# A change to a kernel

A Trainium2 kernel in raw Bass. Each change is traced through the code before it is run; then its result is given, and at the end why.

## The inputs

From the reference program:

~~~python
D_MODEL = 1024
BATCH = 1
SEQ = 128
DEPTH = 2
DEC_BATCH = 1
DEC_SEQ = 512
PAST_LEN = 256
GRID_W = 64
Q_BLOCK = 128
ROPE_THETA = 10000.0
EPS = 1e-6
N_MOD = 6
HEAD_DIM = 64
MIX_W = D_MODEL
MLA_HEADS = 6
MLA_NOPE = 32
MLA_ROPE = 32
MLA_V = 64
KV_RANK = 128
GQA_HEADS = 6
GQA_KV_HEADS = 2
GQA_GROUP = GQA_HEADS // GQA_KV_HEADS
DIFF_HEADS = 4
DIFF_QK = 32
DIFF_V = 64
MLA_W = MLA_HEADS * MLA_V
GQA_W = GQA_HEADS * HEAD_DIM
DIFF_W = DIFF_HEADS * DIFF_V
IN_SIZES = (MLA_HEADS * (MLA_NOPE + MLA_ROPE), KV_RANK, MLA_ROPE,
            GQA_HEADS * HEAD_DIM, GQA_KV_HEADS * HEAD_DIM, GQA_KV_HEADS * HEAD_DIM,
            DIFF_HEADS * 2 * DIFF_QK, DIFF_HEADS * 2 * DIFF_QK, DIFF_HEADS * DIFF_V)
IN_COLS = sum(IN_SIZES)
N_GROUPS = 4
EXPERTS_PER_GROUP = 4
N_EXPERTS = N_GROUPS * EXPERTS_PER_GROUP
TOP_K = 2
D_FF_EXPERT = 256
kernel_name = 'hybrid_diffusion_prefix_trunk_step'
~~~

The reference program's inputs, by name, type and shape:

~~~text
x_prompt: float32 [1, 128, 1024]
x_sample: float32 [1, 512, 1024]
c: float32 [1, 1024]
cache_mla_ckv: float32 [1, 2, 256, 128]
cache_mla_krope: float32 [1, 2, 256, 32]
cache_gqa_k: float32 [1, 2, 256, 2, 64]
cache_gqa_v: float32 [1, 2, 256, 2, 64]
cache_diff_k: float32 [1, 2, 256, 4, 2, 32]
cache_diff_v: float32 [1, 2, 256, 4, 64]
c_ctx: float32 [1024]
norm1_g: float32 [2, 1024]
norm2_g: float32 [2, 1024]
w_mod: float32 [2, 1024, 6144]
b_mod: float32 [2, 6144]
w_in: float32 [2, 1024, 1952]
mla_kv_norm_g: float32 [2, 128]
mla_w_uk: float32 [2, 128, 6, 32]
mla_w_uv: float32 [2, 128, 6, 64]
gqa_q_norm_g: float32 [2, 64]
gqa_k_norm_g: float32 [2, 64]
diff_lambda: float32 [2, 4, 32]
diff_norm_g: float32 [2, 64]
w_out: float32 [2, 1024, 1024]
moe_w_group: float32 [2, 1024, 4]
moe_b_group: float32 [2, 4]
moe_w_router: float32 [2, 1024, 16]
moe_b_router: float32 [2, 16]
moe_w_gate: float32 [2, 16, 1024, 256]
moe_w_up: float32 [2, 16, 1024, 256]
moe_w_down: float32 [2, 16, 256, 1024]
final_norm_g: float32 [1024]
~~~

## The kernel

This version passes the check below. Parts that the changes do not touch are left out, as marked.

~~~python
from contextlib import ExitStack, nullcontext
import numpy as np
import concourse.bass as bass
from concourse import mybir
F32 = mybir.dt.float32
I32 = mybir.dt.int32
ALU = mybir.AluOpType
ACT = mybir.ActivationFunctionType
AX = mybir.AxisListType
P = 128
D = 1024
KC = D // P
DEPTH = 2
T_CTX, T_LAT, PAST = 128, 512, 256
NT = (T_CTX + T_LAT) // P
# ... lines 16 to 20 left out
FF = 256
NE, NGRP, EPG = 16, 4, 4
BLK = [(0, 512), (512, 928), (928, 1440), (1440, 1952)]
N_PAIR = 2 * NT * P
N_ET = (N_PAIR + NE * (P - 1)) // P
N_SLOT = N_ET * P
MIN_ET = -(-N_PAIR // P)
# ... lines 28 to 42 left out
    if h < HM:
        return h * 64
    if h < HM + HG:
        j, g = divmod(h - HM, GKV)
        return 384 + (g * GJ + j) * 64
    return 768 + ((h - HM - HG) // 2) * 64
MAPS_OF_BLOCK = [[h for h in range(N_UNIT) if score_map(h)[0] == b] for b in range(8)]
WO_COLS = [(0, 384), (384, 768), (768, 1024)]
RING = 4
N_MOD = 12
MOD_MID = 6
def ring_uses():
    uses = [("mod", 0, j) for j in range(N_MOD)]
    for l in range(DEPTH):
        uses += [("in", l, b) for b in range(len(BLK))]
        uses += [("out", l, b) for b in range(len(WO_COLS))]
        if l + 1 < DEPTH:
            uses += [("mod", l + 1, j) for j in range(MOD_MID)]
        uses += [("moe", l, i) for i in range(N_ET)]
        if l + 1 < DEPTH:
            uses += [("mod", l + 1, j) for j in range(MOD_MID, N_MOD)]
# ... lines 64 to 71 stand in the diff
    mod_rows = scratch("mod_rows", (DEPTH, 2, 6 * D))
    h_rows = scratch("h_rows", (NT * P, D))
    slot_token = scratch("slot_token", (N_SLOT, 1), I32)
    y_rows = scratch("y_rows", (N_SLOT, D))
    ctx = ExitStack()
    with ctx:
        def sb(name, cols, dt=F32):
            return ctx.enter_context(nc.sbuf_tensor(name, [P, cols], dt))
        def sem(name):
            return ctx.enter_context(nc.semaphore(name))
        x = sb("x", NT * D)
        hT_region = sb("hT_region", KC * NT * P)
        ring = sb("ring", RING * 4096)
        arena = sb("arena", 6 * KEYS + NU * 768 + NT * D)
        qz = sb("qz", 12 * P)
        work = sb("work", 3072)
        k_tok = sb("k_tok", 2 * 640)
        ckvT = sb("ckvT", P)
        ident = sb("ident", P)
        ones = sb("ones", P)
        tri = sb("tri", P)
# ... lines 93 to 121 left out
        ps = ctx.enter_context(nc.psum_tensor("ps", [P, 8, 512], F32))
        x_t = [x[:, t * D:(t + 1) * D] for t in range(NT)]
        hT = hT_region[:].rearrange("p (c n) -> p c n", c=KC)
        slot = [ring[:, s * 4096:(s + 1) * 4096] for s in range(RING)]
# ... lines 126 to 136 left out
        y_out = [arena[:, 13312 + 1024 * s:13312 + 1024 * (s + 1)] for s in range(2)]
        hg = [hT_region[:, 1024 * s:1024 * (s + 1)] for s in range(2)]
        hgT = [hT_region[:, 2048 + 1024 * s:2048 + 1024 * (s + 1)].rearrange("p (c n) -> p c n", c=KC)
# ... lines 140 to 151 left out
        sig = [work[:, 256 * s:256 * (s + 1)] for s in range(2)]
        hid = [work[:, 512 + 256 * s:512 + 256 * (s + 1)] for s in range(2)]
        hidT = [work[:, 1024 + 256 * s:1024 + 256 * (s + 1)].rearrange("p (c n) -> p c n", c=2)
                for s in range(2)]
        pair_q = [[qz[:, (2 * s + i) * P:(2 * s + i + 1) * P] for i in range(2)] for s in range(2)]
        quad_q = [[qz[:, (4 + 4 * s + i) * P:(5 + 4 * s + i) * P] for i in range(4)] for s in range(2)]
        ss1, rs1 = small[:, 0:5], small[:, 5:10]
        ss9, rs9 = small[:, 10:19], small[:, 20:29]
        inv9 = small[:, 30:39]
        mx = small[:, 40:42]
        negm = small[:, 42:44]
        sums = small[:, 44:84]
        rec = small[:, 84:86]
        lam4 = small[:, 86:90]
        lam = small[:, 90:91]
        ss4, rs4 = small[:, 92:96], small[:, 96:100]
        dsc = small[:, 100:101]
        ss2, rs2 = small[:, 104:109], small[:, 109:114]
        ssf, rsf = small[:, 114:119], small[:, 119:124]
        k_view = [k_tok[:, 640 * s:640 * (s + 1)] for s in range(2)]
        def mod_row(j):
            q, k = divmod(j % 8, 2)
            return modrow[32 * q:32 * q + 2, k * 512:(k + 1) * 512]
# ... lines 175 to 181 stand in the diff
        s_modbias = sem("s_modbias")
        s_rowout = [sem(f"s_rowout{s}") for s in range(3)]
        s_modcol = sem("s_modcol")
        s_ctxout = sem("s_ctxout")
        s_gate1 = sem("s_gate1")
        s_bcast = sem("s_bcast")
        s_hout = sem("s_hout")
        s_scatter = sem("s_scatter")
        s_idx = sem("s_idx")
        s_hg = [[sem(f"s_hg{l}_{s}") for s in range(2)] for l in range(DEPTH)]
        s_yout = [[sem(f"s_yout{l}_{s}") for s in range(2)] for l in range(DEPTH)]
        s_yin = [sem(f"s_yin{s}") for s in range(2)]
        s_fill = sem("s_fill")
        s_final = sem("s_final")
        c_const = sem("c_const")
        c_cond = sem("c_cond")
        c_e = sem("c_e")
        x_ready = sem("x_ready")
        mod_done = sem("mod_done")
        mod_evac = sem("mod_evac")
# ... lines 202 to 207 left out
        z_done = sem("z_done")
# ... lines 209 to 230 left out
        lam_e = sem("lam_e")
        ss4_ready = sem("ss4_ready")
        rs4_ready = sem("rs4_ready")
        o_ready = sem("o_ready")
        oT_done = sem("oT_done")
        oT_evac_d = sem("oT_evac_d")
        oT_evac_a = sem("oT_evac_a")
        wo_done = sem("wo_done")
        xo_done = sem("xo_done")
        ss2_ready = sem("ss2_ready")
        rs2_ready = sem("rs2_ready")
        h2_ready = sem("h2_ready")
        h2T_done = sem("h2T_done")
        h2T_evac_d = sem("h2T_evac_d")
        h2T_evac_a = sem("h2T_evac_a")
        rt_done = sem("rt_done")
        lg_ready = sem("lg_ready")
        r_sub = sem("r_sub")
        r_exp = sem("r_exp")
        r_mask = sem("r_mask")
# ... lines 251 to 267 stand in the diff
        N_Q = NT * 8
        N_S = NT * N_UNIT
        N_S5 = (NT - 1) * N_UNIT
        block = ctx.enter_context(nc.Block())
        def row_b(v, n, parts=P):
            return v.unsqueeze(0).to_broadcast([parts, n])
        def key_norm_rows(pool, l, t, rsqrt):
            pool.wait_ge(ss9_ready, l * NT + t + 1)
            rsqrt(rs9, ss9, 9).then_inc(rs9_ready, 1)
            if t == 0:
                pool.wait_ge(k_ready, l * NT + 1)
                pool.wait_ge(z_used_a, l * 3 * NT + 3)
                kb = k_view[0]
                for dst, src in (
                        (o["new_mla_ckv"][0, l], kb[:, 0:128]),
                        (o["new_mla_krope"][0, l], kb[:, 160:192]),
                        (o["new_gqa_k"][0, l].rearrange("s g n -> s (g n)"), kb[:, 256:384]),
                        (o["new_diff_k"][0, l].rearrange("s h k n -> s (h k n)"), kb[:, 384:640]),
                        (o["new_gqa_v"][0, l].rearrange("s g n -> s (g n)"), V[:, 2, 384:512]),
                        (o["new_diff_v"][0, l].rearrange("s h n -> s (h n)"), V[:, 2, 512:768])):
# ... lines 288 to 297 stand in the diff
        tiles_used = {}
        def load_tiles_used(eng, l):
            eng.wait_ge(experts_ready, l + 1)
# ... lines 301 to 312 stand in the diff
            RT[0] += n
            return v
        def v3(v, n):
            return v.rearrange("p (t n) -> p t n", n=n)
        def v4(v):
            return v.rearrange("p (t g e) -> p t g e", t=NT, g=NGRP)
        r_gm, r_gs, r_gex, r_gtop = rt(5), rt(20), rt(20), rt(5)
        r_t1, r_t2, r_t3, r_og = rt(20), rt(20), rt(5), rt(20)
        r_sel, r_es, r_m1, r_m2, r_o1, r_o2 = rt(80), rt(20), rt(5), rt(5), rt(20), rt(20)
        r_es2, r_d, r_ex2, r_den = rt(20), rt(5), rt(5), rt(5)
        r_O1, r_O2, r_M = rt(80), rt(80), rt(80)
        r_cn, r_rank, r_big, r_add = rt(80), rt(80), rt(400), rt(80)
        r_c, r_nt, r_incl, r_excl = rt(16), rt(16), rt(16), rt(16)
        r_sl, r_ex = rt(10), rt(N_ET)
# ... lines 327 to 365 stand in the diff
                             a[name][l].rearrange("(p c) n -> p c n", c=KC)[:, :, c0:c1]
                             ).then_inc(w_landed[g % RING], 16)
        @block.gpsimd
        def _(pool):
            dma = pool.dma_start
            dma(x_t[0], a["x_prompt"][0]).then_inc(s_setup_dma, 16)
            dma(x[:, D:].rearrange("p (t n) -> p t n", t=NT - 1),
                a["x_sample"][0].rearrange("(t p) n -> p t n", p=P)).then_inc(s_setup_dma, 16)
            for l in range(DEPTH):
                for k in range(2):
                    dma(mod_rows[l, k], a["b_mod"][l]).then_inc(s_modbias, 16)
            dma(rope[:].rearrange("p (t n) -> p t n", t=NT),
                a["rope_table"].rearrange("(t p) n -> p t n", p=P)).then_inc(s_setup_dma, 16)
            for v in (ident[:], wuk[:], qz[:], k_tok[:], idx[:]):
                pool.memset(v, 0.0 if v is not None and v.dtype == F32 else 0)
            pool.memset(tri[:], 1.0)
            pool.memset(ones[:], 1.0)
            pool.memset(le[:], 1.0)
            pool.memset(lt[:], 1.0)
            pool.memset(negh[:], -0.5)
# ... lines 386 to 405 left out
            pool.sem_inc(c_const, 1)
# ... lines 407 to 410 left out
            def mod_store(l, j):
                pool.wait_ge(mod_evac, l * N_MOD + j + 1)
# ... lines 413 to 423 left out
            for l in range(DEPTH):
# ... lines 425 to 457 left out
                if l == 0:
                    for j in range(N_MOD):
# ... lines 460 to 468 left out
                if l == 0:
                    dma(y_rows[MIN_ET * P:, :].rearrange("(i p) n -> p i n", p=P),
                        x_t[0].unsqueeze(1).to_broadcast([P, N_ET - MIN_ET, D])).then_inc(s_fill, 16)
# ... lines 472 to 487 left out
                dma(gain_b, row_b(a["norm2_g"][l], D)).then_inc(s_bcast, 16)
                for t in range(NT):
                    pool.wait_ge(ss2_ready, l * NT + t + 1)
                    rsqrt(rs2[:, t:t + 1], ss2[:, t:t + 1], 1).then_inc(rs2_ready, 1)
                    pool.wait_ge(h2_ready, l * NT + t + 1)
                    dma(h_rows[t * P:(t + 1) * P, :], h2).then_inc(s_hout, 16)
                if l + 1 < DEPTH:
                    mod_store(l + 1, 0)
                pool.wait_ge(slots_ready, l + 1)
                for k in range(2):
                    for t in range(NT):
                        c = k * NT + t
                        pool.indirect_dma_start(
                            out=slot_token, out_offset=bass.IndirectOffsetOnAxis(ap=slots_i[:, c:c + 1], axis=0),
                            in_=tok_id[:, t:t + 1], in_offset=None).then_inc(s_scatter, 16)
                pool.wait_ge(s_scatter, l * 160 + 160)
                dma(idx[:], slot_token.rearrange("(i p) one -> p (i one)", p=P), allow_slow_non_contiguous=True).then_inc(s_idx, 16)
                pool.wait_ge(s_idx, l * 16 + 16)
                pool.wait_ge(s_hout, l * 80 + 80)
                if l == 0:
# ... lines 508 to 523 stand in the diff
                        ).then_inc(s_hg[l][i % 2], 16)
                    if i >= 2:
                        y_store(i - 2)
                    if i == 1 and l + 1 < DEPTH:
                        for j in range(1, MOD_MID):
                            mod_store(l + 1, j)
                        mod_columns(l + 1)
                y_store(N_ET - 2)
                y_store(N_ET - 1)
# ... lines 533 to 539 stand in the diff
                    for k in range(2):
                        pool.indirect_dma_start(
                            out=y_in[t % 2][k], out_offset=None, in_=y_rows,
                            in_offset=bass.IndirectOffsetOnAxis(ap=slots_i[:, k * NT + t:k * NT + t + 1], axis=0)
                        ).then_inc(s_yin[t % 2], 16)
                if l + 1 < DEPTH:
                    for j in range(MOD_MID, N_MOD):
                        mod_store(l + 1, j)
            dma(gain_b, row_b(a["final_norm_g"], D)).then_inc(s_final, 16)
            for t in range(NT):
                pool.wait_ge(f_ss, t + 1)
                rsqrt(rsf[:, t:t + 1], ssf[:, t:t + 1], 1).then_inc(f_rs, 1)
            for t in range(NT):
                pool.wait_ge(f_out, t + 1)
                dst = o["y_prompt"][0] if t == 0 else o["y_sample"][0, (t - 1) * P:t * P, :]
                dma(dst, x_t[t]).then_inc(s_final, 16)
            pool.wait_ge(s_final, 16 * (NT + 1))
            pool.wait_ge(s_ctxout, DEPTH * 96)
        @block.scalar
        def _(act):
            for k, src in enumerate((a["c_ctx"], a["c"][0])):
# ... lines 561 to 563 left out
            def mod_copy(l, j):
                act.wait_ge(mod_done, l * N_MOD + j + 1)
                if j >= 8:
                    act.wait_ge(s_rowout[0], 64 * (l + 1))
                elif l >= 1:
                    act.wait_ge(s_rowout[j // 4], 64 * l)
                    act.wait_ge(s_rowout[2], 64 * l)
                act.activation(mod_row(j), ps[0:2, 2 + j % 2, :], ACT.Copy).then_inc(mod_evac, 1)
            for j in range(N_MOD):
                mod_copy(0, j)
            for l in range(DEPTH):
# ... lines 575 to 580 left out
                def hT_copy(t):
                    act.wait_ge(hT_done, l * 2 * NT + 2 * t + 2)
                    act.wait_ge(a1_ready, l + 1)
                    for q in range(4):
                        c = 4 + q
                        k = min(t, 1)
                        last = act.activation(hT[:, c, t * P:(t + 1) * P], ps[:, 7, q * P:(q + 1) * P],
                                              ACT.Identity, bias=mod_c[:, 0, k, c:c + 1],
                                              scale=mod_c[:, 1, k, c:c + 1])
                    last.then_inc(hT_evac, 1)
                def z_copies(t):
                    act.wait_ge(z_used_d, l * 4 * NT + 4 * t + 1)
                    act.activation(q_tok[t][:, 0:384].rearrange("p (h n) -> p h n", h=HM)[:, :, 0:32],
                                   ps[:, 0, 0:384].rearrange("p (h n) -> p h n", h=HM)[:, :, 0:32],
                                   ACT.Copy).then_inc(z_used_a, 1)
                    act.wait_ge(z_used_d, l * 4 * NT + 4 * t + 3)
                    act.activation(V[:, 2 + t, 384:512], ps[:, 2, 128:256], ACT.Copy).then_inc(z_used_a, 1)
                    act.wait_ge(z_used_d, l * 4 * NT + 4 * t + 4)
                    act.activation(V[:, 2 + t, 512:768], ps[:, 3, 256:512], ACT.Copy).then_inc(z_used_a, 1)
                def key_copies_a(u):
                    act.wait_ge(k1_done, l * NU + u + 1)
                    act.wait_ge(k2_done, l * NU + u + 1)
                    act.activation(ckvT[:], ps[:, 4, 0:128], ACT.Copy)
                    act.activation(kT[:, 3:6, KCOL[u]:KCOL[u] + P],
                                   ps[:, 4, 128:512].rearrange("p (j n) -> p j n", j=3),
                                   ACT.Copy).then_inc(kA_evac, 1)
                def key_copies_b(u):
                    act.wait_ge(k2_done, l * NU + u + 2)
                    act.activation(kT[:, 0:3, KCOL[u]:KCOL[u] + P],
                                   ps[:, 5, 0:384].rearrange("p (j n) -> p j n", j=3), ACT.Copy)
                    act.activation(V[:, u, 0:384], ps[:, 6, 0:384], ACT.Copy).then_inc(kB_evac, 1)
# ... lines 612 to 632 left out
                def query_copies(gb):
# ... lines 634 to 636 left out
                    if b < 6:
                        act.activation(pair_q[b % 2][1][64:128, :], src[64:128, :], ACT.Copy).then_inc(qz_a, 1)
                    else:
                        act.activation(quad_q[b % 2][2][64:96, :], src[64:96, :], ACT.Copy)
                        act.activation(quad_q[b % 2][3][96:128, :], src[96:128, :], ACT.Copy).then_inc(qz_a, 1)
# ... lines 642 to 657 left out
                def probsT(n):
# ... lines 659 to 662 left out
                    act.activation(prT[n % 2][:, 384:768], ps[:, 5, 0:384], ACT.Copy).then_inc(pt5_evac, 1)
# ... lines 664 to 677 left out
                def oT_copy(t):
                    act.wait_ge(oT_done, l * 2 * NT + 2 * t + 2)
                    act.activation(hT[:, 4:8, t * P:(t + 1) * P],
                                   ps[:, 5, :].rearrange("p (c n) -> p c n", c=4), ACT.Copy).then_inc(oT_evac_a, 1)
# ... lines 682 to 688 left out
                def h2T_copy(t):
                    act.wait_ge(h2T_done, l * 2 * NT + 2 * t + 2)
                    if t >= 1:
                        act.wait_ge(rt_done, l * NT + t)
                    act.activation(h2T[:, 4:8, :], ps[:, 7, :].rearrange("p (c n) -> p c n", c=4),
                                   ACT.Copy).then_inc(h2T_evac_a, 1)
                oT_copy(0)
                for t in range(NT):
                    if t + 1 < NT:
                        oT_copy(t + 1)
                    norm2_sums(t)
                    h2T_copy(t)
                act.wait_ge(r_sub, 2 * l + 1)
                act.activation(r_gex, r_gs, ACT.Exp).then_inc(r_exp, 1)
                act.wait_ge(r_sub, 2 * l + 2)
                act.activation(r_ex2, r_d, ACT.Exp).then_inc(r_exp, 1)
                if l + 1 < DEPTH:
                    for j in range(MOD_MID):
                        mod_copy(l + 1, j)
                load_tiles_used(act, l)
# ... lines 709 to 725 stand in the diff
                    for j in range(MOD_MID, N_MOD):
                        mod_copy(l + 1, j)
            for t in range(NT):
                act.wait_ge(x_ready, DEPTH * NT + t + 1)
                act.activation(work[:, 1024 * (t % 2):1024 * (t % 2 + 1)], x_t[t], ACT.Square, scale=D ** -0.5,
                               accum_out=ssf[:, t:t + 1]).then_inc(f_ss, 1)
                act.drain()
        @block.vector
        def _(dve):
            tt, ts, stt, cp = dve.tensor_tensor, dve.tensor_scalar, dve.scalar_tensor_tensor, dve.tensor_copy
            red = dve.tensor_reduce
            dve.wait_ge(c_e, 1)
            ts(cond_e[:], cond_e[:], 1.0, None, ALU.add)
            dve.drain()
            dve.reciprocal(cond_e[:], cond_e[:])
            dve.drain()
            tt(silu_c[:], cond[:], cond_e[:], ALU.mult).then_inc(c_cond, 1)
            dve.wait_ge(c_const, 1)
            dve.wait_ge(s_setup_dma, 64)
            dve.sem_inc(x_ready, NT)
            dve.sem_inc(o_evac, 1)
            for l in range(DEPTH):
                dve.wait_ge(s_modcol, l * 32 + 32)
                dve.wait_ge(s_small, (l + 1) * (16 * N_SMALL_IN))
                for k in range(2):
                    last = stt(mod_c[:, 1, k, :], mod_c[:, 1, k, :], 1.0, n1col[:], ALU.add, ALU.mult)
                last.then_inc(a1_ready, 1)
# ... lines 753 to 755 left out
                def hT_copy(t):
                    dve.wait_ge(hT_done, l * 2 * NT + 2 * t + 1)
                    for c in range(4):
                        k = min(t, 1)
                        last = ts(hT[:, c, t * P:(t + 1) * P], ps[:, 7, c * P:(c + 1) * P],
                                  mod_c[:, 1, k, c:c + 1], mod_c[:, 0, k, c:c + 1], ALU.mult, ALU.add)
                    last.then_inc(hT_evac, 1)
                def rotate(t, src, H, w, outs):
# ... lines 764 to 766 left out
                    C = rope_c[:, 0:n].rearrange("p (h k w) -> p h k w", h=H, k=2)
                    S = rope_s[:, 0:n].rearrange("p (h k w) -> p h k w", h=H, k=2)
# ... lines 769 to 772 left out
                    for o_ in outs:
                        tt(o_[:, :, 0:w], C[:, :, 0, :], S[:, :, 1, :], ALU.subtract)
                        last = tt(o_[:, :, w:2 * w], S[:, :, 0, :], C[:, :, 1, :], ALU.add)
                    dve.drain()
                    return last
                def z_block(t, b):
                    dve.wait_ge(z_done, l * 4 * NT + 4 * t + b + 1)
# ... lines 780 to 782 left out
                    if b == 0:
# ... lines 784 to 789 left out
                        cp(junk[:, 0:128], z[:, 384:512])
# ... lines 791 to 795 left out
                    elif b == 1:
# ... lines 797 to 799 left out
                        cp(junk, qv)
# ... lines 801 to 813 left out
                    elif b == 2:
                        kv = z[:, 0:128]
                        cp(junk[:, 0:128], kv)
# ... lines 817 to 829 left out
                    else:
# ... lines 831 to 840 left out
                        dve.sem_inc(k_ready, 1)
# ... lines 842 to 863 left out
                def query_copies(gb):
# ... lines 865 to 867 left out
                    if b < 6:
                        cp(pair_q[b % 2][0][0:64, :], src[0:64, :]).then_inc(qz_d, 1)
                    else:
                        cp(quad_q[b % 2][0][0:32, :], src[0:32, :])
                        cp(quad_q[b % 2][1][32:64, :], src[32:64, :]).then_inc(qz_d, 1)
# ... lines 873 to 885 left out
                def probsT(n):
# ... lines 887 to 890 left out
                    cp(prT[n % 2][:, 0:w], ps[:, 4, 0:w]).then_inc(pt4_evac, 1)
# ... lines 892 to 945 left out
                def oT_copy(t):
                    dve.wait_ge(oT_done, l * 2 * NT + 2 * t + 1)
                    cp(hT[:, 0:4, t * P:(t + 1) * P],
                       ps[:, 4, :].rearrange("p (c n) -> p c n", c=4)).then_inc(oT_evac_d, 1)
                def x_add(t, b):
# ... lines 951 to 955 left out
                    dve.wait_ge(wo_done, l * 15 + n + 1)
# ... lines 957 to 971 left out
                def h2T_copy(t):
# ... lines 973 to 975 left out
                    cp(h2T[:, 0:4, :], ps[:, 6, :].rearrange("p (c n) -> p c n", c=4)).then_inc(h2T_evac_d, 1)
# ... lines 977 to 1040 left out
                cp(r_cn, ps[:, 6, 128:208])
                cp(r_rank, ps[:, 6, 256:336])
# ... lines 1043 to 1060 left out
                dve.drain()
                red(r_incl, b5, AX.X, ALU.add)
                dve.drain()
                b6 = r_big[0:1, 0:N_ET * NE].rearrange("p (i e) -> p i e", e=NE)
                tt(b6, r_incl[0:1, :].unsqueeze(1).to_broadcast([1, N_ET, NE]),
                   iota_t[0:1, :].unsqueeze(2).to_broadcast([1, N_ET, NE]), ALU.is_le)
                tt(r_excl, r_incl, r_nt, ALU.subtract)
                dve.drain()
                red(r_ex[0:1, :], b6, AX.X, ALU.add)
                stt(v3(r_rank, NE), r_excl.unsqueeze(1).to_broadcast([P, NT, NE]), float(P), v3(r_rank, NE),
                    ALU.mult, ALU.add)
                dve.drain()
                cp(experts_i[0:1, N_ET:N_ET + 1], r_incl[0:1, NE - 1:NE])
                dve.drain()
                ts(experts_i[0:1, 0:N_ET], r_ex[0:1, :], float(NE - 1), None, ALU.min).then_inc(experts_ready, 1)
                tt(r_O1, r_O1, r_rank, ALU.mult)
                tt(r_O2, r_O2, r_rank, ALU.mult)
                dve.drain()
                red(r_sl[:, 0:NT], v3(r_O1, NE), AX.X, ALU.add)
                red(r_sl[:, NT:2 * NT], v3(r_O2, NE), AX.X, ALU.add)
                dve.drain()
# ... lines 1082 to 1096 stand in the diff
                        dve.drain()
# ... lines 1098 to 1119 stand in the diff
                    if i >= 1:
                        hiddenT(i - 1)
                    if i < N_ET:
                        hidden(i)
                    if i >= 1:
                        y_copy(i - 1)
                    if i + 1 < N_ET:
                        rows_in(i + 1)
                for t in range(NT):
                    n = (3, 2)[t % 2]
                    dve.wait_ge(s_yin[t % 2], l * (32 * n) + 32 * (t // 2 + 1))
                    y1, y2 = y_in[t % 2]
                    ts(y1, y1, rout_w[:, t:t + 1], None, ALU.mult)
                    dve.drain()
                    stt(y1, y2, rout_w[:, NT + t:NT + t + 1], y1, ALU.mult, ALU.add)
                    dve.drain()
                    tt(y1, y1, gate2b[:, min(t, 1), :], ALU.mult)
                    dve.drain()
                    tt(x_t[t], x_t[t], y1, ALU.add).then_inc(x_ready, 1)
                    dve.drain()
            dve.wait_ge(s_final, 16)
# ... lines 1141 to 1144 left out
        def _(pe):
# ... lines 1146 to 1148 left out
            pe.sem_inc(k2_done, 1)
            pe.sem_inc(hT_evac, 1)
            pe.sem_inc(kA_evac, 1)
            pe.sem_inc(kB_evac, 1)
            pe.wait_ge(c_cond, 1)
            def mod_chunk(l, j):
                g = USE_AT["mod", l, j]
                pe.wait_ge(w_landed[g % RING], USE_CUM[g])
                if l * N_MOD + j >= 1:
                    pe.wait_ge(mod_evac, max(l * N_MOD + j - 1, 1))
                w = slot[g % RING].rearrange("p (c n) -> p c n", c=KC)
                for c in range(KC):
                    last = mm(ps[0:2, 2 + j % 2, :], silu_v[:, :, c], w[:, c, :],
                              start=(c == 0), stop=(c == KC - 1))
                last.then_inc(mod_done, 1)
            for j in range(N_MOD):
                mod_chunk(0, j)
            pe.wait_ge(c_const, 1)
            for l in range(DEPTH):
                w_slots = {}
                def landed(kind, i):
                    g = USE_AT[kind, l, i]
                    pe.wait_ge(w_landed[g % RING], USE_CUM[g])
                    return slot[g % RING]
                def hT_round(t, r):
                    pe.wait_ge(xn_ready, l * NT + t + 1)
                    pe.wait_ge(hT_evac, l * 2 * NT + 2 * t + r + 1)
                    for q in range(4):
                        last = tr(ps[:, 7, q * P:(q + 1) * P], xn[t % 2][:, 4 * r + q:D:KC])
                    last.then_inc(hT_done, 1)
                def z_block(t, b):
                    if t == 0:
                        w_slots["in", b] = landed("in", b)
                        if b == 0:
                            pe.wait_ge(mod_evac, (l + 1) * N_MOD)
# ... lines 1184 to 1191 left out
                    for c in range(KC):
                        last = mm(ps[:, b, 0:n], hT[:, c, t * P:(t + 1) * P], w[:, c, :],
                                  start=(c == 0), stop=(c == KC - 1))
                    last.then_inc(z_done, 1)
# ... lines 1196 to 1245 left out
                def scores(n):
                    t, h = divmod(n, N_UNIT)
                    b, part, plane, _, _ = score_map(h)
# ... lines 1249 to 1262 left out
                def probsT(n):
# ... lines 1264 to 1271 left out
                    for c in range(3):
                        last = tr(ps[:, 4, c * P:(c + 1) * P], pr[n % 2][:, c * P:(c + 1) * P])
                    last.then_inc(pt4_done, 1)
                    if n > N_UNIT:
                        pe.wait_ge(pt5_evac, l * N_S5 + n - N_UNIT)
                    for c in range(3):
                        last = tr(ps[:, 5, c * P:(c + 1) * P], pr[n % 2][:, (3 + c) * P:(4 + c) * P])
                    last.then_inc(pt5_done, 1)
                def values(n):
# ... lines 1281 to 1287 left out
                    for c, u in enumerate(units):
                        last = mm(ps[:, 6, (n % 2) * 64:(n % 2 + 1) * 64], prT[n % 2][:, c * P:(c + 1) * P],
                                  V[:, u, vc:vc + 64], start=(c == 0), stop=(c == len(units) - 1))
                    last.then_inc(pv_done, 1)
# ... lines 1292 to 1306 left out
                def oT_round(t, r):
# ... lines 1308 to 1313 left out
                    for q in range(4):
                        last = tr(ps[:, 4 + r, q * P:(q + 1) * P], q_tok[t][:, 4 * r + q:D:KC])
                    last.then_inc(oT_done, 1)
                def out_block(t, b):
                    n = 3 * t + b
                    if t == 0:
                        w_slots["out", b] = landed("out", b)
# ... lines 1321 to 1328 left out
                    for c in range(KC):
                        last = mm(ps[:, n % 4, 0:w_], hT[:, c, t * P:(t + 1) * P], w[:, c, :],
                                  start=(c == 0), stop=(c == KC - 1))
                    last.then_inc(wo_done, 1)
                def h2T_rounds(t):
# ... lines 1334 to 1341 left out
                    for r in range(2):
                        for q in range(4):
                            last = tr(ps[:, 6 + r, q * P:(q + 1) * P], h2[:, 4 * r + q:D:KC])
                        last.then_inc(h2T_done, 1)
                def router(t):
# ... lines 1347 to 1349 left out
                    for c in range(KC):
                        last = mm(ps[:, 6, 0:20], h2T[:, c, :], w[:, c, :], start=(c == 0), stop=(c == KC - 1))
                    last.then_inc(rt_done, 1)
# ... lines 1353 to 1356 left out
                    if t + 1 < NT:
                        oT_round(t + 1, 0)
                    if t >= 1:
                        h2T_rounds(t - 1)
                    out_block(t, 1)
                    if t + 1 < NT:
                        oT_round(t + 1, 1)
                    if t >= 1:
                        router(t - 1)
                    out_block(t, 2)
                h2T_rounds(NT - 1)
                router(NT - 1)
                pe.wait_ge(xo_done, l * 15 + 15)
                if l + 1 < DEPTH:
                    mod_chunk(l + 1, 0)
                pe.wait_ge(r_mask, l + 1)
                pe.wait_ge(lg_ready, l * NT + NT)
                mm(ps[:, 6, 128:208], ones[:], r_M, start=True, stop=True)
                mm(ps[:, 6, 256:336], tri[:], r_M, start=True, stop=True).then_inc(r_count, 1)
                def rows_T(i):
# ... lines 1377 to 1428 stand in the diff
                load_tiles_used(pe, l)
                rows_T(0)
                for i in range(N_ET + 1):
                    if i >= 1:
                        hidden_T(i - 1)
                    if i < N_ET:
                        gate_up(i)
                    if i >= 1:
                        down(i - 1)
                    if i + 1 < N_ET:
                        rows_T(i + 1)
                if l + 1 < DEPTH:
                    for j in range(MOD_MID, N_MOD):
                        mod_chunk(l + 1, j)
_INS = ['x_prompt', 'x_sample', 'c', 'cache_mla_ckv', 'cache_mla_krope', 'cache_gqa_k', 'cache_gqa_v',
        'cache_diff_k', 'cache_diff_v', 'c_ctx', 'norm1_g', 'norm2_g', 'w_mod', 'b_mod', 'w_in',
        'mla_kv_norm_g', 'mla_w_uk', 'mla_w_uv', 'gqa_q_norm_g', 'gqa_k_norm_g', 'diff_lambda', 'diff_norm_g',
        'w_out', 'moe_w_group', 'moe_b_group', 'moe_w_router', 'moe_b_router', 'moe_w_gate', 'moe_w_up',
        'moe_w_down', 'final_norm_g']
_OUTS = [('y_prompt', (1, T_CTX, D)), ('y_sample', (1, T_LAT, D)),
         ('new_mla_ckv', (1, DEPTH, T_CTX, RANK)), ('new_mla_krope', (1, DEPTH, T_CTX, 32)),
         ('new_gqa_k', (1, DEPTH, T_CTX, GKV, 64)), ('new_gqa_v', (1, DEPTH, T_CTX, GKV, 64)),
         ('new_diff_k', (1, DEPTH, T_CTX, HD, 2, 32)), ('new_diff_v', (1, DEPTH, T_CTX, HD, 64))]
# ... lines 1452 to 1464 left out
def _layer_consts():
    out = np.zeros((DEPTH, 8), np.float32)
    for i in range(DEPTH):
# ... lines 1468 to 1470 left out
def kernel(**inputs):
# ... lines 1472 to 1485 left out
    return tuple(r.results[0][f"out_{name}"] for name, _ in _OUTS)
~~~

## The check

Each version is built for the chip and then run in the instruction-level simulator with its race detector on. The run must end, and the outputs must be finite and agree with the reference within bounds. A version can fail by a data race, a semaphore race, a deadlock, NaN or inf, wrong values, a read of memory that it has not written, or a refusal by the build. The simulator fills memory that was never written with NaN and refuses most reads of bytes that still belong to an earlier tile.

## Change 1, to the kernel above

~~~diff
--- before.py
+++ after.py
@@ -64,8 +64,7 @@
     return uses
 USES = ring_uses()
 USE_AT = {u: g for g, u in enumerate(USES)}
-USE_INC = [32 if u[0] == "moe" else 16 for u in USES]
-USE_CUM = [sum(USE_INC[g % RING:g + 1:RING]) for g in range(len(USES))]
+USE_CUM = [16 * sum(u[0] != "moe" for u in USES[g % RING:g + 1:RING]) for g in range(len(USES))]
 def trunk(nc, a, o):
     def scratch(name, shape, dt=F32):
         return nc.dram_tensor(name, shape, dt).ap()
@@ -175,7 +174,8 @@
         mod_c = modcol[:].rearrange("p (j k c) -> p j k c", j=2, k=2)
         silu_v = silu_c[:].rearrange("p (k c) -> p k c", k=2)
         w_landed = [sem(f"w_landed{s}") for s in range(RING)]
-        wd_landed = [sem(f"wd_landed{s}") for s in range(2)]
+        wgu_landed = [[sem(f"wgu_landed{l}_{s}") for s in range(RING)] for l in range(DEPTH)]
+        wd_landed = [[sem(f"wd_landed{l}_{s}") for s in range(2)] for l in range(DEPTH)]
         s_setup_dma = sem("s_setup_dma")
         s_small = sem("s_small")
         s_cond = sem("s_cond")
@@ -251,17 +251,17 @@
         r_count = sem("r_count")
         slots_ready = sem("slots_ready")
         experts_ready = sem("experts_ready")
-        gt_done = sem("gt_done")
-        gt_evac_d = sem("gt_evac_d")
-        gt_evac_a = sem("gt_evac_a")
-        gu_done = sem("gu_done")
-        sig_done = sem("sig_done")
-        hid_ready = sem("hid_ready")
-        ht_done = sem("ht_done")
-        ht_evac = sem("ht_evac")
-        dn_done = sem("dn_done")
-        y_evac_d = sem("y_evac_d")
-        y_evac_a = sem("y_evac_a")
+        gt_done = [sem(f"gt_done{l}") for l in range(DEPTH)]
+        gt_evac_d = [sem(f"gt_evac_d{l}") for l in range(DEPTH)]
+        gt_evac_a = [sem(f"gt_evac_a{l}") for l in range(DEPTH)]
+        gu_done = [sem(f"gu_done{l}") for l in range(DEPTH)]
+        sig_done = [sem(f"sig_done{l}") for l in range(DEPTH)]
+        hid_ready = [sem(f"hid_ready{l}") for l in range(DEPTH)]
+        ht_done = [sem(f"ht_done{l}") for l in range(DEPTH)]
+        ht_evac = [sem(f"ht_evac{l}") for l in range(DEPTH)]
+        dn_done = [sem(f"dn_done{l}") for l in range(DEPTH)]
+        y_evac_d = [sem(f"y_evac_d{l}") for l in range(DEPTH)]
+        y_evac_a = [sem(f"y_evac_a{l}") for l in range(DEPTH)]
         f_ss = sem("f_ss")
         f_rs = sem("f_rs")
         f_out = sem("f_out")
@@ -288,10 +288,9 @@
                     pool.dma_start(dst, src).then_inc(s_ctxout, 16)
         def y_copy_a(act, l, i):
             with if_used(act, i):
-                act.wait_ge(dn_done, l * N_ET + i + 1)
+                act.wait_ge(dn_done[l], i + 1)
                 y_buffer_free(act, l, i)
-                act.activation(y_out[i % 2][:, 512:1024], ps[:, 6, :], ACT.Copy).then_inc(y_evac_a, 1)
-            else_count(act, i, (y_evac_a, 1))
+                act.activation(y_out[i % 2][:, 512:1024], ps[:, 6, :], ACT.Copy).then_inc(y_evac_a[l], 1)
         def y_buffer_free(eng, l, i):
             if i >= 2:
                 eng.wait_ge(s_yout[l][i % 2], 16 * (i // 2))
@@ -301,12 +300,6 @@
             tiles_used[eng] = eng.value_load(experts_i[0:1, N_ET:N_ET + 1], min_val=MIN_ET, max_val=N_ET)
         def if_used(eng, i):
             return eng.If(tiles_used[eng] > i) if i >= MIN_ET else nullcontext()
-        def else_count(eng, i, *signals):
-            if i >= MIN_ET:
-                with eng.Else():
-                    eng.drain()
-                    for signal, by in signals:
-                        eng.sem_inc(signal, by)
         RT = [0]
         def rt(n, base=work):
             v = base[:, RT[0]:RT[0] + n]
@@ -327,39 +320,44 @@
         assert RT[0] <= 2048
         @block.sync
         def _(sp):
+            def slot_free(g):
+                uk, ul, ui = USES[g - RING]
+                if uk == "mod":
+                    sp.wait_ge(mod_done, ul * N_MOD + ui + 1)
+                elif uk == "in":
+                    sp.wait_ge(z_done, ul * 4 * NT + 4 * (NT - 1) + ui + 1)
+                elif uk == "out":
+                    sp.wait_ge(wo_done, ul * 15 + 3 * (NT - 1) + ui + 1)
+                elif USES[g][0] == "moe":
+                    sp.wait_ge(gu_done[ul], ui + 1)
+                else:
+                    for tile in range(ui % RING, ui + 1, RING):
+                        if tile >= MIN_ET - RING:
+                            with if_used(sp, tile):
+                                sp.wait_ge(gu_done[ul], tile + 1)
             for g, (kind, l, i) in enumerate(USES):
                 if kind == "moe" and i == 0:
                     load_tiles_used(sp, l)
-                if g >= RING:
-                    uk, ul, ui = USES[g - RING]
-                    if uk == "mod":
-                        sp.wait_ge(mod_done, ul * N_MOD + ui + 1)
-                    elif uk == "in":
-                        sp.wait_ge(z_done, ul * 4 * NT + 4 * (NT - 1) + ui + 1)
-                    elif uk == "out":
-                        sp.wait_ge(wo_done, ul * 15 + 3 * (NT - 1) + ui + 1)
-                    else:
-                        sp.wait_ge(gu_done, ul * N_ET + ui + 1)
                 to = slot[g % RING]
                 if kind == "moe":
-                    wd_free = (dn_done, l * N_ET + i - 1) if i >= 2 else (wo_done, l * 15 + 15)
                     with if_used(sp, i):
                         e = sp.snap(l * NE + sp.value_load(experts_i[0:1, i:i + 1], min_val=0, max_val=NE - 1))
+                        slot_free(g)
                         dst = to.rearrange("p (c k n) -> p c k n", c=KC, k=2)
                         for k, name in enumerate(("moe_w_gate", "moe_w_up")):
                             sp.dma_start(dst[:, :, k, :],
                                          a[name].rearrange("l e (p c) f -> (l e) p c f", c=KC)[e]
-                                         ).then_inc(w_landed[g % RING], 16)
-                        sp.wait_ge(*wd_free)
+                                         ).then_inc(wgu_landed[l][i % RING], 16)
+                        if i >= 2:
+                            sp.wait_ge(dn_done[l], i - 1)
+                        else:
+                            sp.wait_ge(wo_done, l * 15 + 15)
                         sp.dma_start(w_dn[i % 2].rearrange("p (c n) -> p c n", c=2),
                                      a["moe_w_down"].rearrange("l e (p c) n -> (l e) p c n", c=2)[e]
-                                     ).then_inc(wd_landed[i % 2], 16)
-                    if i >= MIN_ET:
-                        with sp.Else():
-                            sp.sem_inc(w_landed[g % RING], 32)
-                            sp.wait_ge(*wd_free)
-                            sp.sem_inc(wd_landed[i % 2], 16)
+                                     ).then_inc(wd_landed[l][i % 2], 16)
                     continue
+                if g >= RING:
+                    slot_free(g)
                 name, (c0, c1) = {"mod": ("w_mod", (i * 512, (i + 1) * 512)), "in": ("w_in", BLK[min(i, 3)]),
                                   "out": ("w_out", WO_COLS[min(i, 2)])}[kind]
                 sp.dma_start(to[:, 0:KC * (c1 - c0)].rearrange("p (c n) -> p c n", c=KC),
@@ -508,16 +506,16 @@
                     pool.wait_ge(s_fill, 16)
                 def y_store(i):
                     with if_used(pool, i):
-                        pool.wait_ge(y_evac_d, l * N_ET + i + 1)
-                        pool.wait_ge(y_evac_a, l * N_ET + i + 1)
+                        pool.wait_ge(y_evac_d[l], i + 1)
+                        pool.wait_ge(y_evac_a[l], i + 1)
                         dma(y_rows[i * P:(i + 1) * P, :], y_out[i % 2]).then_inc(s_yout[l][i % 2], 16)
                 load_tiles_used(pool, l)
                 for i in range(N_ET):
-                    if i < 2:
-                        pool.wait_ge(wo_done, l * 15 + 15)
-                    else:
-                        pool.wait_ge(gt_done, l * N_ET + i - 1)
                     with if_used(pool, i):
+                        if i < 2:
+                            pool.wait_ge(wo_done, l * 15 + 15)
+                        else:
+                            pool.wait_ge(gt_done[l], i - 1)
                         pool.indirect_dma_start(
                             out=hg[i % 2], out_offset=None, in_=h_rows,
                             in_offset=bass.IndirectOffsetOnAxis(ap=idx[:, i:i + 1], axis=0)
@@ -533,7 +531,6 @@
                 for i in range(MIN_ET - 2, N_ET):
                     with if_used(pool, i):
                         pool.wait_ge(s_yout[l][i % 2], 16 * (i // 2 + 1))
-                pool.wait_ge(gu_done, l * N_ET + N_ET)
                 for t in range(NT):
                     if t >= 2:
                         pool.wait_ge(x_ready, l * NT + NT + t - 1)
@@ -709,17 +706,16 @@
                 for i in range(N_ET + 1):
                     if i < N_ET:
                         with if_used(act, i):
-                            act.wait_ge(gt_done, l * N_ET + i + 1)
+                            act.wait_ge(gt_done[l], i + 1)
                             if i >= 2:
-                                act.wait_ge(gu_done, l * N_ET + i - 1)
+                                act.wait_ge(gu_done[l], i - 1)
                             act.activation(hgT[i % 2][:, 4:8, :], ps[:, 1, :].rearrange("p (c n) -> p c n", c=4),
-                                           ACT.Copy).then_inc(gt_evac_a, 1)
-                            act.wait_ge(gu_done, l * N_ET + i + 1)
+                                           ACT.Copy).then_inc(gt_evac_a[l], 1)
+                            act.wait_ge(gu_done[l], i + 1)
                             if i >= 2:
-                                act.wait_ge(hid_ready, l * N_ET + i - 1)
+                                act.wait_ge(hid_ready[l], i - 1)
                             act.activation(sig[i % 2], ps[:, 2 + i % 2, 0:FF], ACT.Exp, scale=-1.0
-                                           ).then_inc(sig_done, 1)
-                        else_count(act, i, (gt_evac_a, 1), (sig_done, 1))
+                                           ).then_inc(sig_done[l], 1)
                     if i >= 1:
                         y_copy_a(act, l, i - 1)
                 if l + 1 < DEPTH:
@@ -1082,15 +1078,14 @@
                 cp(slots_i[:], r_sl).then_inc(slots_ready, 1)
                 def rows_in(i):
                     with if_used(dve, i):
-                        dve.wait_ge(gt_done, l * N_ET + i + 1)
+                        dve.wait_ge(gt_done[l], i + 1)
                         if i >= 2:
-                            dve.wait_ge(gu_done, l * N_ET + i - 1)
-                        cp(hgT[i % 2][:, 0:4, :], ps[:, 0, :].rearrange("p (c n) -> p c n", c=4)).then_inc(gt_evac_d, 1)
-                    else_count(dve, i, (gt_evac_d, 1))
+                            dve.wait_ge(gu_done[l], i - 1)
+                        cp(hgT[i % 2][:, 0:4, :], ps[:, 0, :].rearrange("p (c n) -> p c n", c=4)).then_inc(gt_evac_d[l], 1)
                 def hidden(i):
                     with if_used(dve, i):
                         G_ = ps[:, 2 + i % 2, :]
-                        dve.wait_ge(sig_done, l * N_ET + i + 1)
+                        dve.wait_ge(sig_done[l], i + 1)
                         ts(sig[i % 2], sig[i % 2], 1.0, None, ALU.add)
                         dve.drain()
                         dve.reciprocal(sig[i % 2], sig[i % 2])
@@ -1098,22 +1093,19 @@
                         tt(sig[i % 2], sig[i % 2], G_[:, 0:FF], ALU.mult)
                         dve.drain()
                         if i >= 2:
-                            dve.wait_ge(ht_done, l * N_ET + i - 1)
-                        tt(hid[i % 2], sig[i % 2], G_[:, FF:2 * FF], ALU.mult).then_inc(hid_ready, 1)
-                    else_count(dve, i, (hid_ready, 1))
+                            dve.wait_ge(ht_done[l], i - 1)
+                        tt(hid[i % 2], sig[i % 2], G_[:, FF:2 * FF], ALU.mult).then_inc(hid_ready[l], 1)
                 def hiddenT(i):
                     with if_used(dve, i):
-                        dve.wait_ge(ht_done, l * N_ET + i + 1)
+                        dve.wait_ge(ht_done[l], i + 1)
                         if i >= 2:
-                            dve.wait_ge(dn_done, l * N_ET + i - 1)
-                        cp(hidT[i % 2], ps[:, 4, 0:FF].rearrange("p (c n) -> p c n", c=2)).then_inc(ht_evac, 1)
-                    else_count(dve, i, (ht_evac, 1))
+                            dve.wait_ge(dn_done[l], i - 1)
+                        cp(hidT[i % 2], ps[:, 4, 0:FF].rearrange("p (c n) -> p c n", c=2)).then_inc(ht_evac[l], 1)
                 def y_copy(i):
                     with if_used(dve, i):
-                        dve.wait_ge(dn_done, l * N_ET + i + 1)
+                        dve.wait_ge(dn_done[l], i + 1)
                         y_buffer_free(dve, l, i)
-                        cp(y_out[i % 2][:, 0:512], ps[:, 5, :]).then_inc(y_evac_d, 1)
-                    else_count(dve, i, (y_evac_d, 1))
+                        cp(y_out[i % 2][:, 0:512], ps[:, 5, :]).then_inc(y_evac_d[l], 1)
                 load_tiles_used(dve, l)
                 rows_in(0)
                 for i in range(N_ET + 1):
@@ -1377,52 +1369,48 @@
                     with if_used(pe, i):
                         pe.wait_ge(s_hg[l][i % 2], 16 * (i // 2 + 1))
                         if i >= 1:
-                            pe.wait_ge(gt_evac_d, l * N_ET + i)
-                            pe.wait_ge(gt_evac_a, l * N_ET + i)
+                            pe.wait_ge(gt_evac_d[l], i)
+                            pe.wait_ge(gt_evac_a[l], i)
                         else:
                             pe.wait_ge(xo_done, l * 15 + 15)
                         for c in range(KC):
                             last = tr(ps[:, c // 4, (c % 4) * P:(c % 4 + 1) * P], hg[i % 2][:, c:D:KC])
-                        last.then_inc(gt_done, 1)
-                    else_count(pe, i, (gt_done, 1))
+                        last.then_inc(gt_done[l], 1)
                 def gate_up(i):
                     with if_used(pe, i):
-                        w = landed("moe", i).rearrange("p (c n) -> p c n", c=KC)
-                        pe.wait_ge(gt_evac_d, l * N_ET + i + 1)
-                        pe.wait_ge(gt_evac_a, l * N_ET + i + 1)
+                        pe.wait_ge(wgu_landed[l][i % RING], 32 * (i // RING + 1))
+                        w = slot[USE_AT["moe", l, i] % RING].rearrange("p (c n) -> p c n", c=KC)
+                        pe.wait_ge(gt_evac_d[l], i + 1)
+                        pe.wait_ge(gt_evac_a[l], i + 1)
                         if i >= 2:
-                            pe.wait_ge(hid_ready, l * N_ET + i - 1)
+                            pe.wait_ge(hid_ready[l], i - 1)
                         elif l + 1 < DEPTH:
                             pe.wait_ge(mod_evac, (l + 1) * N_MOD + MOD_MID)
                         for c in range(KC):
                             last = mm(ps[:, 2 + i % 2, :], hgT[i % 2][:, c, :], w[:, c, :],
                                       start=(c == 0), stop=(c == KC - 1))
-                        last.then_inc(gu_done, 1)
-                    else_count(pe, i, (gu_done, 1))
+                        last.then_inc(gu_done[l], 1)
                 def hidden_T(i):
                     with if_used(pe, i):
-                        pe.wait_ge(hid_ready, l * N_ET + i + 1)
+                        pe.wait_ge(hid_ready[l], i + 1)
                         if i >= 1:
-                            pe.wait_ge(ht_evac, l * N_ET + i)
+                            pe.wait_ge(ht_evac[l], i)
                         for c in range(2):
                             last = tr(ps[:, 4, c * P:(c + 1) * P], hid[i % 2][:, c:FF:2])
-                        last.then_inc(ht_done, 1)
-                    else_count(pe, i, (ht_done, 1))
+                        last.then_inc(ht_done[l], 1)
                 def down(i):
                     with if_used(pe, i):
-                        n = ((N_ET + 1) // 2, N_ET // 2)[i % 2]
-                        pe.wait_ge(wd_landed[i % 2], l * (16 * n) + 16 * (i // 2 + 1))
-                        pe.wait_ge(ht_evac, l * N_ET + i + 1)
+                        pe.wait_ge(wd_landed[l][i % 2], 16 * (i // 2 + 1))
+                        pe.wait_ge(ht_evac[l], i + 1)
                         if i >= 1:
-                            pe.wait_ge(y_evac_d, l * N_ET + i)
-                            pe.wait_ge(y_evac_a, l * N_ET + i)
+                            pe.wait_ge(y_evac_d[l], i)
+                            pe.wait_ge(y_evac_a[l], i)
                         w = w_dn[i % 2].rearrange("p (c n) -> p c n", c=2)
                         for k in range(2):
                             for c in range(2):
                                 last = mm(ps[:, 5 + k, :], hidT[i % 2][:, c, :], w[:, c, k * 512:(k + 1) * 512],
                                           start=(c == 0), stop=(c == 1))
-                        last.then_inc(dn_done, 1)
-                    else_count(pe, i, (dn_done, 1))
+                        last.then_inc(dn_done[l], 1)
                 if l + 1 < DEPTH:
                     for j in range(1, MOD_MID):
                         mod_chunk(l + 1, j)
~~~

### Trace

**Step 1. Hunks in order.**
- `USE_CUM` counts only non-moe uses, 16 each. `USE_INC` goes.
- `wgu_landed[l][s]` is new (8 semaphores). `wd_landed` becomes per layer (2 to 4).
- Eleven expert-stage semaphores become lists by layer.
- `y_copy_a` uses layer counts and loses its else branch. The `else_count` definition goes.
- Sync engine: `slot_free(g)` is new. For a moe use it now runs inside the If. Gate/up loads signal `wgu_landed`, and the down load signals `wd_landed[l]`. The Else goes.
- Pool: the `y_store` waits are renamed, the gather's wait moves into the If, and `pool.wait_ge(gu_done, l * N_ET + N_ET)` is removed.
- Scalar, Vector and PE expert code: waits and increments are renamed, offsets `l * N_ET` dropped, elses dropped. It touches banks 0 to 6, hg, hgT, sig, hid, hidT, y_out, w_dn and the ring.

**Step 2. Constants.** N_PAIR = 2·5·128 = 1280. N_ET = (1280 + 16·127)//128 = 3312//128 = 25. MIN_ET = 10. Uses: mod layer 0 at g 0..11, in 12..15, out 16..18, mod(1,0..5) 19..24, moe layer 0 25..49, mod(1,6..11) 50..55, in 56..59, out 60..62, moe layer 1 63..87. Let n be the used tile count, 10 to 25; the used tiles are the prefix 0..n-1.

**Step 3. Does `USE_CUM` still match `w_landed`?** Only the final non-moe `dma_start` increments `w_landed[g % RING]`, by 16. Slot 2 gets g = 2, 6, 10, 14, 18, 22, then moe uses, then g = 50. The sum at 22 is 96 and at 50 is 112, whatever n is. PE's `landed` is now called for non-moe kinds only in the printed code, since `gate_up` takes `slot[USE_AT["moe", l, i] % RING]` directly. The DMA for g = 50 comes after a wait on expert matmuls that PE issued after `mod_chunk(1, 3)` had waited for 96, so two loads never fill one count together.

**Step 4. `wgu_landed`.** Tile i adds 32 to index i % 4. PE waits `32 * (i // RING + 1)`: tile 0 needs 32, tile 5 needs 64 on index 1, tile 24 needs 224 on index 0 (tiles 0,4,...,24 make seven). Index i % 4 differs from ring slot (25+i) % 4 or (63+i) % 4, but the mapping is one to one within a layer. Could tile i's early engine increments satisfy tile i-4's wait? `slot_free` has waited `gu_done[l] >= i - 3`, so tile i-4's matmul is complete. No mixing.

**Step 5. Slot reuse before the first tiles.** At g = 25..28 the earlier uses are mod(1,2..5): `mod_done >= 15..18`. PE runs `mod_chunk(l + 1, j)` for j 1..5 before the expert loop. At g = 63 it is in block 3, `z_done` 20+16+4 = 40; at g = 64..66 it is out 0..2. All these tiles are below 10, so the waits are unconditional.

**Step 6. Slot reuse after a skipped tail.** g = 50 has ui = 21. The loop visits 1, 5, 9, 13, 17, 21, and tiles of at least 6 wait. Tile 9 waits `gu_done[0] >= 10` unconditionally; 13 waits for 14 only if n > 13; and so on. For ui = 22 it starts at 6, for 23 at 7, for 24 at 8. Take n = 15: slot classes end at 13, 14, 11 and 12, and each is waited on by its own conditional wait. With n = 10 the ends are 9, 6, 7, 8, all unconditional. No wait asks for a tile that is not run, so there is no hang. `tiles_used[sp]` still holds layer 0's count at g = 53; the reload happens at g = 63.

**Step 7. Down weights.** Tile i waits `dn_done[l] >= i - 1`, which means tile i-2 is finished and w_dn[i % 2] is free. PE waits `16 * (i // 2 + 1)`: tile 0 needs 16, tile 11 needs 96 on index 1, tile 24 needs 208 on index 0. The per-layer semaphore removes the old 13/12 offset. For i < 2 the wait on `wo_done` remains. Circularity: the load for tile i needs `down(i - 2)`, which PE issues after `gate_up(i - 1)`, whose weights were issued on the sync queue earlier. It progresses.

**Step 8. PE, Vector and Scalar handshakes.** Tile 0: PE waits `s_hg` and `xo_done`, transposes, gt_done[l] = 1. Vector and Scalar wait 1 and raise both evacs to 1. `gate_up(0)` waits 1 on each, gu_done = 1. Scalar waits 1, sig_done = 1; Vector gives hid_ready = 1. `hidden_T(0)` waits 1; `hiddenT(0)` gives ht_evac 1; `down(0)` waits 1; both y evacs reach 1.
Tile 12 (n > 12): `rows_T` waits evacs >= 12, `gate_up` waits hid_ready >= 11 for bank 2, and hgT[0] reuse waits gu_done >= 11. These are the old thresholds less l·25. With n = 15, tiles 15..24 are skipped on every engine and their waits lie inside the same Ifs. Each semaphore stops at 15 and nothing outside an If asks for more.

**Step 9. Banks after the experts.** Does `mod_chunk(1, 6)` write bank 2 while the last tile is still being read there? `hidden_T(n-1)` waits `hid_ready[l] >= n`. Vector raises it after reading G_, and Vector itself had waited for Scalar's `sig_done`. PE order then protects banks 2 and 3.

**Step 10. Gather on Pool.** `gt_done[l] >= i - 1` guards hg[i % 2], covering tile i-2's transposes. Moved inside the If, it applies exactly where a gather exists. The s_hg counts see one gather in flight per parity, because PE waited on the previous one before transposing.

**Step 11. The removed `gu_done` wait before the y_in gathers.** Where y_in lies is left out; it may overlay hg or hgT. Is the last read of those ordered? Pool's `y_store(n-1)` waits `y_evac_d[l] >= n` and `y_evac_a[l] >= n`. Those follow dn_done = n, incremented by `down(n-1)`, which PE issues after `gate_up(n-1)`; the TensorE page of the Trainium skill says matmuls start and complete in program order. sig, hid and hidT reads lie in the same chain. The loop from `MIN_ET - 2` then waits for each used tile's `s_yout`, 8 and 9 unconditionally, so y_rows has landed. The removed wait added nothing.

**Step 12. Drains lost with the elses.** They stood only in skipped branches, before a manual increment. Vector's next work after its tiles waits `s_yin`, raised after Pool saw both y evacs. Scalar's tile writes are signalled by their own completion. No printed access leans on a removed drain.

**Step 13. Layer crossing of experts_i.** Layer 1 rewrites it on Vector. The sync engine's layer 0 reads precede its mod(1,6..11) DMAs, which PE waits for before `mod_evac` and layer 1's z blocks. Ordered.

**Step 14. Semaphore space.** Growth is 8 + 2 + 11 = 21. The printed list is near a hundred, some lines hidden, against the 256 on the core, of which some are reserved. The full total cannot be formed, but the margin looks wide. Operands of the engine instructions are unchanged in memory and dtype.

**Step 15. Weighing.** No fault was met. The riskiest new access is the mod load at g = 50..53 into a slot last read by a conditional tile; `if tile >= MIN_ET - RING` with its conditional `sp.wait_ge(gu_done[ul], tile + 1)` closes it. The next is the y_in gather, closed by the `y_evac` waits in `y_store`. The residual doubt is the left-out lines and how the builder handles the extra conditional blocks. The forecast is a pass.

Verdict before the run: it passes the check (chance of passing: 90 in 100).

### Result

The version passed the check.

## Why change 1 passed

A near version deadlocked:

~~~text
DeadlockException: Deadlock detected!
simulate(): machine quiescent with 10 timeline(s) still parked — deadlock:
  The program has branches, so an instruction said to be still to come may never run.
  Core 0: PL is stuck at I-1785 (CompareAndBranch, just before kernel.py:519): gt_done0 (Sem200) is 20 and must be >= 21. PE I-14620 (Matmult, kernel.py:1140) would have added 1, but PE has gone past it and it hasn't run.
  Core 0: SP is stuck at I-714 (DMACopy, kernel.py:363): z_done (Sem154) is 20 and must be >= 37. PE I-14995 (Matmult, kernel.py:1185) would add 1, but comes 44 instructions after I-14944, where PE is stuck; 19 more instructions would add to it.
[cut]
~~~

From that version to this one:

~~~diff
--- before.py
+++ after.py
@@ -512,9 +512,9 @@
                 load_tiles_used(pool, l)
                 for i in range(N_ET):
-                    if i < 2:
-                        pool.wait_ge(wo_done, l * 15 + 15)
-                    else:
-                        pool.wait_ge(gt_done[l], i - 1)
                     with if_used(pool, i):
+                        if i < 2:
+                            pool.wait_ge(wo_done, l * 15 + 15)
+                        else:
+                            pool.wait_ge(gt_done[l], i - 1)
                         pool.indirect_dma_start(
                             out=hg[i % 2], out_offset=None, in_=h_rows,
~~~

Without the Else increments, `gt_done[l]` stops at the number of tiles used. Every wait on it that asks for more than that number must therefore be skipped. The Pool gather is the place most easily missed: tile i needs `pool.wait_ge(gt_done[l], i - 1)` before it overwrites `hg[i % 2]`. In this version that wait stands under `with if_used(pool, i):`, so a skipped tile asks for nothing.

The near version keeps the wait above the If, where every trip from i = 2 makes it, used or not. Its message reads `gt_done0 (Sem200) is 20 and must be >= 21`, and 21 is i - 1 at i = 22. A final count of 20 fits 20 used tiles, 0 to 19. Trip 21 asks for 20 and passes; trip 22 asks for 21, and PE "has gone past" the transpose that would add it. The SP entry, `z_done` 20 against 37, is layer 1's first input block (20 + 16 + 1) and is likely downstream.

In the kernel before the change `else_count(pe, i, (gt_done, 1))` raised the count for skipped tiles, so an unconditional wait was safe. The rule comes from the code and the message: a count raised only in a branch may be awaited at a fixed threshold beyond the guaranteed tiles only under the same condition or one that implies it, as tile i's condition implies that of tile i - 2.

On a chip. No chip run of this version is shown, and a pass in the simulator leaves that open.

The trace in hindsight. The forecast was right. Steps 8 and 10 decide it: step 8 finds that each count stops at the used number and no wait outside an If asks for more, and step 10 places the gather's wait "exactly where a gather exists". Step 10 does not spell out the hang that the other placement causes. Step 6 does the same work for ring slots after a skipped tail. Step 11 left the place of `y_in` open but closed the risk through the `y_evac_d` and `y_evac_a` waits. Step 14 rested on left-out semaphore lines; the pass settles that the build accepts the count. It also settles, for the inputs tried, the doubt about the conditional blocks. Runs with other used-tile counts are not run here.

To carry over. When Else-branch increments are removed from a loop whose tail is skipped at run time, list every wait on those semaphores on every engine and check that each wait above the guaranteed count sits under the condition of its increment or one that implies it. Try the first trip whose threshold exceeds the used count.
